# Cross-attention query projection: scratch tiles, operand formation and product order of the Winograd pairs

A Trainium2 kernel in Tile, reviewed for correctness before it was run.

## The reference

~~~python
import math
import jax, jax.numpy as jnp
from jax import lax
import numpy as np
D_MODEL = 1024
BATCH = 1
SEQ = 1024
DEPTH = 1
MEM_LEN = 256
RMS_EPS = 1e-6
SB_HEADS = 16
SB_HEAD_DIM = 64
SB_WIDTH = SB_HEADS * SB_HEAD_DIM
SB_BLOCK = 128
SSM_EXPAND = 2
SSM_INNER = SSM_EXPAND * D_MODEL
SSM_HEAD_DIM = 64
SSM_HEADS = SSM_INNER // SSM_HEAD_DIM
SSM_GROUPS = 4
SSM_STATE = 128
SSM_CONV = 4
SSM_CHUNK = 128
SSM_CONV_DIM = SSM_INNER + 2 * SSM_GROUPS * SSM_STATE
XA_HEADS = 4
XA_HEAD_DIM = D_MODEL // XA_HEADS
FFN_HIDDEN = ((8 * D_MODEL + 767) // 768) * 256
IN_SIZES = (SB_WIDTH, SB_WIDTH, SB_WIDTH, SSM_INNER, SSM_CONV_DIM, SSM_HEADS, D_MODEL, D_MODEL)
IN_WIDTH = 3 * SB_WIDTH + SSM_INNER + SSM_CONV_DIM + SSM_HEADS + 2 * D_MODEL
kernel_name = "hybrid_stickbreak_ssd_gated_block"
def _split(a, sizes):
    idx = tuple(int(i) for i in np.cumsum(sizes)[:-1])
    return jnp.split(a, idx, axis=-1)
def rms_norm(x, g):
    xf = x.astype(jnp.float32)
    y = xf * lax.rsqrt(jnp.mean(xf * xf, axis=-1, keepdims=True) + RMS_EPS)
    return (y * g.astype(jnp.float32)).astype(x.dtype)
def stick_breaking_attention(q, k, v):
    bsz, seq = q.shape[0], q.shape[1]
    qf = jnp.swapaxes(q.astype(jnp.float32), 1, 2) * (SB_HEAD_DIM ** -0.5)
    kf = jnp.swapaxes(k.astype(jnp.float32), 1, 2)
    vf = jnp.swapaxes(v.astype(jnp.float32), 1, 2)
    outs = []
    for blk in range(seq // SB_BLOCK):
        t0 = blk * SB_BLOCK
        t1 = t0 + SB_BLOCK
        z = jnp.einsum('bhtd,bhsd->bhts', qf[:, :, t0:t1], kf[:, :, :t1])
        causal = jnp.arange(t1)[None, :] < (t0 + jnp.arange(SB_BLOCK))[:, None]
        log_1mb = jnp.where(causal, jax.nn.log_sigmoid(-z), 0.0)
        tail = lax.cumsum(log_1mb, axis=3, reverse=True)
        w = jnp.where(causal, jnp.exp(z + tail), 0.0)
        outs.append(jnp.einsum('bhts,bhsd->bhtd', w, vf[:, :, :t1]))
    o = jnp.concatenate(outs, axis=2)
    return jnp.swapaxes(o, 1, 2).reshape(bsz, seq, SB_WIDTH)
def ssd_chunked(x, dt, a, bm, cm):
    b, l, h, p = x.shape
    g, n = bm.shape[2], bm.shape[3]
    e = h // g
    c = l // SSM_CHUNK
    xc = (x * dt[..., None]).reshape(b, c, SSM_CHUNK, g, e, p)
    a_dt = (dt * a).reshape(b, c, SSM_CHUNK, g, e).transpose(0, 1, 3, 4, 2)
    a_cs = jnp.cumsum(a_dt, axis=-1)
    bc = bm.reshape(b, c, SSM_CHUNK, g, n)
    cc = cm.reshape(b, c, SSM_CHUNK, g, n)
    tril = jnp.tril(jnp.ones((SSM_CHUNK, SSM_CHUNK), dtype=bool))
    decay = jnp.exp(jnp.where(tril, a_cs[..., :, None] - a_cs[..., None, :], -jnp.inf))
    cb = jnp.einsum('bclgn,bcsgn->bcgls', cc, bc)
    y_diag = jnp.einsum('bcgls,bcgels,bcsgep->bclgep', cb, decay, xc)
    decay_to_end = jnp.exp(a_cs[..., -1:] - a_cs)
    states = jnp.einsum('bclgn,bcgel,bclgep->bcgepn', bc, decay_to_end, xc)
    chunk_decay = jnp.exp(a_cs[..., -1])
    def step(prev, inp):
        st, dec = inp
        return prev * dec[..., None, None] + st, prev
    init = jnp.zeros((b, g, e, p, n), dtype=states.dtype)
    _, prev_states = lax.scan(step, init, (jnp.moveaxis(states, 1, 0), jnp.moveaxis(chunk_decay, 1, 0)))
    prev_states = jnp.moveaxis(prev_states, 0, 1)
    y_off = jnp.einsum('bclgn,bcgepn,bcgel->bclgep', cc, prev_states, jnp.exp(a_cs))
    return (y_diag + y_off).reshape(b, l, h, p)
def ssd_branch(z, xbc, dt_raw, conv_w, conv_b, dt_bias, a_log, d_skip, g_norm):
    bsz, seq = xbc.shape[0], xbc.shape[1]
    xbc = lax.conv_general_dilated(
        xbc, conv_w[:, None, :].astype(xbc.dtype), window_strides=(1,),
        padding=[(SSM_CONV - 1, 0)], dimension_numbers=('NWC', 'WIO', 'NWC'),
        feature_group_count=SSM_CONV_DIM)
    xbc = jax.nn.silu(xbc.astype(jnp.float32) + conv_b.astype(jnp.float32))
    xs, bm, cm = _split(xbc, (SSM_INNER, SSM_GROUPS * SSM_STATE, SSM_GROUPS * SSM_STATE))
    dt = jax.nn.softplus(dt_raw.astype(jnp.float32) + dt_bias.astype(jnp.float32))
    a = -jnp.exp(a_log.astype(jnp.float32))
    xh = xs.reshape(bsz, seq, SSM_HEADS, SSM_HEAD_DIM)
    y = ssd_chunked(xh, dt, a,
                    bm.reshape(bsz, seq, SSM_GROUPS, SSM_STATE),
                    cm.reshape(bsz, seq, SSM_GROUPS, SSM_STATE))
    y = y + d_skip.astype(jnp.float32)[:, None] * xh
    y = y.reshape(bsz, seq, SSM_INNER) * jax.nn.silu(z.astype(jnp.float32))
    yg = y.reshape(bsz, seq, SSM_GROUPS, SSM_INNER // SSM_GROUPS)
    yg = yg * lax.rsqrt(jnp.mean(yg * yg, axis=-1, keepdims=True) + RMS_EPS)
    return yg.reshape(bsz, seq, SSM_INNER) * g_norm.astype(jnp.float32)
def memory_cross_attention(h, mem_n, w_xq, w_xkv, w_xo):
    bsz, seq = h.shape[0], h.shape[1]
    q = (h @ w_xq).reshape(bsz, seq, XA_HEADS, XA_HEAD_DIM)
    k, v = _split(mem_n @ w_xkv, (D_MODEL, D_MODEL))
    k = k.reshape(bsz, MEM_LEN, XA_HEADS, XA_HEAD_DIM)
    v = v.reshape(bsz, MEM_LEN, XA_HEADS, XA_HEAD_DIM)
    s = jnp.einsum('bshd,bmhd->bhsm', q.astype(jnp.float32), k.astype(jnp.float32)) * (XA_HEAD_DIM ** -0.5)
    p = jax.nn.softmax(s, axis=-1)
    o = jnp.einsum('bhsm,bmhd->bshd', p, v.astype(jnp.float32)).reshape(bsz, seq, D_MODEL)
    return o.astype(h.dtype) @ w_xo
def swiglu(h, w_gu, w_down):
    gate, up = _split(h @ w_gu, (FFN_HIDDEN, FFN_HIDDEN))
    return (jax.nn.silu(gate) * up) @ w_down
def setup_inputs(seed: int = 0) -> dict:
    key = jax.random.key(seed)
    ks = jax.random.split(key, 32)
    f32 = jnp.float32
    def dense(k, shape, fan_in):
        return jax.random.normal(k, shape, f32) * (fan_in ** -0.5)
    def gain(k, shape):
        return 1.0 + 0.02 * jax.random.normal(k, shape, f32)
    dt0 = jnp.exp(jax.random.uniform(ks[5], (DEPTH, SSM_HEADS), f32,
                                     minval=math.log(1e-3), maxval=math.log(1e-1)))
    dt_bias = dt0 + jnp.log(-jnp.expm1(-dt0))
    a_log = jnp.log(jax.random.uniform(ks[6], (DEPTH, SSM_HEADS), f32, minval=1.0, maxval=16.0))
    return {
        "x": jax.random.normal(ks[0], (BATCH, SEQ, D_MODEL), f32),
        "mem": jax.random.normal(ks[1], (BATCH, MEM_LEN, D_MODEL), f32),
        "g_pre_mix": gain(ks[2], (DEPTH, D_MODEL)),
        "w_in": dense(ks[3], (DEPTH, D_MODEL, IN_WIDTH), D_MODEL),
        "conv_w": dense(ks[4], (DEPTH, SSM_CONV, SSM_CONV_DIM), SSM_CONV),
        "conv_b": 0.01 * jax.random.normal(ks[7], (DEPTH, SSM_CONV_DIM), f32),
        "dt_bias": dt_bias,
        "a_log": a_log,
        "d_skip": 1.0 + 0.1 * jax.random.normal(ks[8], (DEPTH, SSM_HEADS), f32),
        "g_ssm_norm": gain(ks[9], (DEPTH, SSM_INNER)),
        "w_br_att": dense(ks[10], (DEPTH, SB_WIDTH, D_MODEL), SB_WIDTH),
        "w_br_ssm": dense(ks[11], (DEPTH, SSM_INNER, D_MODEL), SSM_INNER),
        "w_mix_out": dense(ks[12], (DEPTH, D_MODEL, D_MODEL), D_MODEL),
        "g_post_mix": gain(ks[13], (DEPTH, D_MODEL)),
        "g_pre_xa": gain(ks[14], (DEPTH, D_MODEL)),
        "g_mem": gain(ks[15], (DEPTH, D_MODEL)),
        "w_xq": dense(ks[16], (DEPTH, D_MODEL, D_MODEL), D_MODEL),
        "w_xkv": dense(ks[17], (DEPTH, D_MODEL, 2 * D_MODEL), D_MODEL),
        "w_xo": dense(ks[18], (DEPTH, D_MODEL, D_MODEL), D_MODEL),
        "g_post_xa": gain(ks[19], (DEPTH, D_MODEL)),
        "g_pre_ffn": gain(ks[20], (DEPTH, D_MODEL)),
        "w_gu": dense(ks[21], (DEPTH, D_MODEL, 2 * FFN_HIDDEN), D_MODEL),
        "w_down": dense(ks[22], (DEPTH, FFN_HIDDEN, D_MODEL), FFN_HIDDEN),
        "g_post_ffn": gain(ks[23], (DEPTH, D_MODEL)),
    }
def reference(x, mem, g_pre_mix, w_in, conv_w, conv_b, dt_bias, a_log, d_skip, g_ssm_norm,
              w_br_att, w_br_ssm, w_mix_out, g_post_mix, g_pre_xa, g_mem, w_xq, w_xkv, w_xo,
              g_post_xa, g_pre_ffn, w_gu, w_down, g_post_ffn):
    bsz, seq = x.shape[0], x.shape[1]
    for l in range(DEPTH):
        h = rms_norm(x, g_pre_mix[l])
        q, k, v, z, xbc, dt_raw, ga, gs = _split(h @ w_in[l], IN_SIZES)
        o_att = stick_breaking_attention(
            q.reshape(bsz, seq, SB_HEADS, SB_HEAD_DIM),
            k.reshape(bsz, seq, SB_HEADS, SB_HEAD_DIM),
            v.reshape(bsz, seq, SB_HEADS, SB_HEAD_DIM)).astype(x.dtype)
        o_ssm = ssd_branch(z, xbc, dt_raw, conv_w[l], conv_b[l], dt_bias[l], a_log[l],
                           d_skip[l], g_ssm_norm[l]).astype(x.dtype)
        merged = jax.nn.sigmoid(ga) * (o_att @ w_br_att[l]) + jax.nn.sigmoid(gs) * (o_ssm @ w_br_ssm[l])
        x = x + rms_norm(merged @ w_mix_out[l], g_post_mix[l])
        h = rms_norm(x, g_pre_xa[l])
        mem_n = rms_norm(mem, g_mem[l])
        x = x + rms_norm(memory_cross_attention(h, mem_n, w_xq[l], w_xkv[l], w_xo[l]), g_post_xa[l])
        h = rms_norm(x, g_pre_ffn[l])
        x = x + rms_norm(swiglu(h, w_gu[l], w_down[l]), g_post_ffn[l])
    return x
_drawn_inputs = setup_inputs
def setup_inputs(seed=0):
    import zlib
    import numpy as np
    out = dict(_drawn_inputs(seed))
    spreads = {}
    factors = {'conv_b': 6.044,
     'g_ssm_norm': 4.316,
     'g_post_mix': 3.446,
     'g_pre_xa': 4.465,
     'g_mem': 3.002,
     'g_post_xa': 12.957,
     'g_pre_ffn': 11.753,
     'g_post_ffn': 23.603}
    for name, (base, spread) in spreads.items():
        noise = np.random.default_rng([zlib.crc32(name.encode()), seed]).standard_normal(out[name].shape)
        drawn = base * np.exp(spread * noise) if base else spread * noise
        out[name] = __import__('jax').numpy.asarray(drawn.astype(out[name].dtype))
    for name, factor in factors.items():
        out[name] = (out[name] * factor).astype(out[name].dtype)
    return out
~~~

## The kernel before

This version passed the check below.

Parts that the change does not touch are left out, as marked.

~~~python
from contextlib import ExitStack
import concourse.bass as bass
import concourse.tile as tile
from concourse import mybir
from concourse.masks import make_identity
from concourse._compat import with_exitstack
F32 = mybir.dt.float32
F32R = mybir.dt.float32r
BF16 = mybir.dt.bfloat16
AF = mybir.ActivationFunctionType
ALU = mybir.AluOpType
PSUM = bass.MemoryType.PSUM
DRAM = bass.MemoryType.DRAM
P = 128
S = 1024
D = 1024
KT = D // P
NCH = S // P
HALF = 512
EPS = 1e-6
C_Q, C_K, C_V, C_Z = 0, 1024, 2048, 3072
C_X, C_DT, C_GA = 5120, 8192, 8224
NH, HD = 16, 64
NG, GH = 4, 8
FFN = 2816
NF = FFN // P
ML = 256
FILL_LEFT, FILL_RIGHT = 96, 224
BIG, FAR = 3.0e38, -(2.0 ** 120)
@with_exitstack
def hybrid_block(ctx, tc, a, out, dbg=None):
    nc = tc.nc
    V, A, G, T = nc.vector, nc.scalar, nc.gpsimd, nc.tensor
    def pool(stack, name, bufs=1, space=None, side=None):
# ... lines 35 to 39 left out
        return stack.enter_context(tc.tile_pool(name=name, bufs=bufs, **kw))
    uid = [0]
    def mk(pl, shape, dt, tag, bufs=None):
        uid[0] += 1
        kw = {} if bufs is None else {"bufs": bufs}
        return pl.tile(shape, dt, tag=tag, name=f"{tag}_{uid[0]}", **kw)
    dram = pool(ctx, "scratch", 1, DRAM)
    def scr(name, shape, dt=F32):
        return dram.tile(shape, dt, tag=name, name=name)
# ... lines 49 to 62 left out
    hb_d = [scr(f"hb_d{i}", [P, 4, HALF]) for i in range(2)]
    kT_d = scr("kT_d", [P, KT, ML])
    vx_d = scr("vx_d", [ML, D])
    gu_d = scr("gu_d", [FFN, S])
    x2_d = scr("x2_d", [S, D])
# ... lines 68 to 132 left out
    def rstd_of(ms):
# ... lines 134 to 136 left out
        return r
    def pre_norm(psp, xt, yt, gbc, outs):
        ms = mk(stats, [P, 1], F32, "ms")
        A.activation(yt, xt, AF.Square, scale=D ** -0.5, accum_out=ms)
        V.scalar_tensor_tensor(yt, xt, rstd_of(ms), gbc, ALU.mult, ALU.mult)
        for kh, (hi, lo) in enumerate(outs):
            pt = mk(psp, [P, 4, P], F32, "tr")
            for k in range(4):
                T.transpose(pt[:, k, :], yt[:, (kh * 4 + k) * P:(kh * 4 + k + 1) * P], ident)
# ... lines 146 to 174 left out
    def issue_behind(ins, mark):
        tc.add_manual_dep(ins.ins, mark.ins.name,
                          mybir.DependencyInfo(mybir.DependencyClass.NoSync, mybir.DependencyReason.DATA), reason="order")
    def acc3(ps, w, b, first, last):
        for k in range(4):
            T.matmul(ps, w[0][:, k, :], b[0][:, k, :], start=first and k == 0, stop=False, skip_group_check=True)
            T.matmul(ps, w[0][:, k, :], b[1][:, k, :], start=False, stop=False, skip_group_check=True)
            T.matmul(ps, w[1][:, k, :], b[0][:, k, :], start=False, stop=last and k == 3, skip_group_check=True)
    def winograd_pair(psp, ws, hb, y):
        wa11, ws1, ws2, wa12, ws3, ws4, wa22 = ws
        pa_, pc_ = mk(psp, [P, HALF], F32, "mm"), mk(psp, [P, HALF], F32, "mm")
        acc3(pa_, wa11, hb["b11"], True, False)
        A.activation(y[0][0], pa_, AF.Copy)
        acc3(pc_, ws1, hb["t1"], True, False)
        A.activation(y[1][1], pc_, AF.Copy)
        acc3(pa_, ws2, hb["t2"], False, False)
        A.activation(y[0][1], pa_, AF.Copy)
        pb_ = mk(psp, [P, HALF], F32, "mm")
        acc3(pb_, wa12, hb["b21"], True, True)
        V.tensor_tensor(y[0][0], y[0][0], pb_, ALU.add)
        acc3(pa_, ws3, hb["t3"], False, False)
        V.tensor_tensor(y[1][1], y[1][1], pa_, ALU.add)
        acc3(pc_, ws4, hb["b22"], False, True)
        V.tensor_tensor(y[0][1], y[0][1], pc_, ALU.add)
        acc3(pa_, wa22, hb["t4"], False, True)
        return pa_
    HB = ("b11", "b21", "b22", "t1")
    HT = ("t2", "t3", "t4")
    LATE_GATES = 4
    with ExitStack() as pa:
# ... lines 205 to 248 left out
        with ExitStack() as p1:
# ... lines 250 to 253 left out
            mt4 = pool(p1, "t4mem", 2)
            psp = pool(p1, "ps1", 3, PSUM)
            xts = {}
            def load_x(c):
# ... lines 258 to 277 left out
            def turned(yt, kh):
                pt = mk(psp, [P, 4, P], F32, "tr")
                for k in range(4):
                    T.transpose(pt[:, k, :], yt[:, (kh * 4 + k) * P:(kh * 4 + k + 1) * P], ident)
# ... lines 282 to 287 left out
            def dt_raw(c, q):
                du = mk(mt4, [32, P], F32, "du")
                pdt = mk(psp, [P, HALF], F32, "pdt", bufs=1)
                for k in range(KT):
                    hi, lo = q[k // 4]
# ... lines 293 to 300 left out
            def second_half(c):
# ... lines 302 to 314 left out
                V.tensor_tensor(t2, x22, t1, ALU.subtract)
                q22 = put("b22", c, x22)
                put("t1", c, t1, G)
                V.tensor_tensor(t4_, b21[0], t2, ALU.subtract)
# ... lines 319 to 321 left out
                put("t4", c, t4_, G)
                return lambda: dt_raw(c + 4, (q12, q22))
            def v_out(c, i, x, to):
                A.activation(to, x, AF.Copy)
# ... lines 326 to 362 left out
            for c in range(4):
# ... lines 364 to 369 left out
                if c == 1:
                    columns(psp, "tr", tt, "tc")
                if c > 0:
                    dts_.pop(0)()
# ... lines 374 to 387 left out
        with ExitStack() as p1:
# ... lines 389 to 408 left out
            def dt_chain():
                QT = S // 4
# ... lines 411 to 453 left out
                tied(V.tensor_tensor(key, keep, acs, ALU.subtract))
                for (src, dst), (hi, lo) in zip(((acs, sum_d), (key, key_d)), ((u, e), (rc, q_))):
                    hi, lo = hi.bitcast(F32R), lo.bitcast(F32R)
                    V.tensor_copy(hi, src)
# ... lines 458 to 462 left out
            def token_major(j, c0, put, i0, early=False, beside=()):
# ... lines 464 to 487 left out
                E_ = V if j == 0 else G
# ... lines 489 to 493 left out
                if not early:
                    u = copied(pa_)
                pb_ = bank(1)
                times(pb_, s2, "t2", True, True)
                if not early:
                    times(pa_, b12_, "b21", False, True)
                s4 = b12_
                both(lambda q: G.tensor_tensor(s4[q], b12_[q], s2[q], ALU.subtract))
                for c in range(4):
                    V.tensor_tensor(u[c], u[c], pb_[c], ALU.add)
                pb_ = bank(1)
                times(pb_, s1, "t1", True, False)
                if not early:
                    for c in range(4):
# ... lines 508 to 511 left out
                for c in range(4):
                    w.append(mk(kp, [P, HALF], F32, "zk"))
                    V.tensor_tensor(w[c], u[c], pb_[c], ALU.add)
                times(pb_, s4, "b22", False, True)
                for c in range(4):
                    V.tensor_tensor(w[c], w[c], pa_[c], ALU.add)
                    put(c + 4, i0 + 1, w[c])
                times(pa_, b22_, "t4", False, True)
                for c in range(4):
                    x = mk(kp, [P, HALF], F32, "zk")
                    V.tensor_tensor(x, u[c], pb_[c], ALU.add)
                    put(c + 4, i0, x)
                for c in range(4):
# ... lines 525 to 537 left out
        with ExitStack() as p1:
# ... lines 539 to 543 left out
            dts = mk(pool(p1, "dts"), [P, 2, S // 4], F32, "dts")
            psp = pool(p1, "psx0", 6, PSUM)
            ps1 = pool(p1, "ps1b", 2, PSUM)
            def adjacent(c0):
# ... lines 548 to 551 left out
            def tail(f, acc):
                dst = xs_d[f // 4][:, (f % 4) * P:(f % 4 + 1) * P] if f < 16 else bt_d[f - 16]
                for half in range(2):
                    pt = mk(ps1, [P, HALF], F32, "tr")
                    for c in range(4):
                        cc = half * 4 + c
# ... lines 558 to 593 left out
            def pair(c0, f, fin, npool, beside=()):
                ws = winograd_weights(rp, sfp, swp, adjacent(c0), npool)
                y = [mk(t4, [P, S], F32, "b4") for _ in range(2)]
                ys = [[t[:, 0:HALF], t[:, HALF:S]] for t in y]
                p = winograd_pair(psp, ws, hb, ys)
                while pend:
                    tail(*pend.pop(0))
# ... lines 601 to 609 left out
            def dt_columns():
                for i, dst in enumerate((dtm, acm)):
                    src = dts[:, i]
                    ps = mk(ps1, [P, HALF], F32, "tr")
                    for j in range(2):
                        T.transpose(ps[:, j * P:(j + 1) * P], src[:, j * P:(j + 1) * P], ident)
# ... lines 616 to 642 left out
        with ExitStack() as p2:
# ... lines 644 to 658 left out
            PIN = 8
            FQ = 1
            def dense(c0, evac):
# ... lines 662 to 664 left out
                def part(half, kk):
                    def run():
                        if kk == 0:
                            st["ps"] = mk(psm, [P, HALF], F32, "mm")
                        whi, wlo = st["w"]
                        for k in range(kk * FQ, kk * FQ + FQ):
# ... lines 671 to 678 left out
            def qk_proj(hp):
# ... lines 680 to 703 left out
                def ev_k(ps, half):
# ... lines 705 to 707 left out
                    for j in range(2):
# ... lines 709 to 711 left out
                        if hp > 0:
                            for d, t in zip((kh, kl), parts):
                                for r in range(2):
                                    nc.sync.dma_start(d[r * HD:(r + 1) * HD, sl].bitcast(F32), t[rows_])
# ... lines 716 to 730 left out
            def scores(h, half, tb, ns_):
                def run():
# ... lines 733 to 736 left out
                    L = (b + 1) * P
# ... lines 738 to 748 left out
            LAG = 4
            def values(h, half, ns_):
                st = {}
                ni = 4 * (half + 1)
                def tr(i):
                    t0 = max(0, i - 4 * half)
                    pt = mk(pst, [P, HALF], F32, "tr")
                    for tb in range(t0, 4):
                        T.transpose(pt[:, tb * P:(tb + 1) * P], ns_[tb][:, i * P:(i + 1) * P], ident)
# ... lines 758 to 779 left out
                def step(i):
                    def run():
                        if i < ni:
                            tr(i)
                        if i >= LAG:
                            av(i - LAG)
# ... lines 786 to 803 left out
            NM = 2 * NH
# ... lines 805 to 822 left out
    with ExitStack() as p3:
        AHEAD = 2
# ... lines 825 to 840 left out
        NROW = 2
        HEADS, ONES = (0, 32), 64
# ... lines 843 to 999 left out
        def branch(g, half, f):
# ... lines 1001 to 1003 left out
            fs = slice(f % 4 * P, (f % 4 + 1) * P)
            pb = mk(ps, [P, HALF], F32, "mm", bufs=2)
            for k in range(4):
                mm3(pb, w[:, k, 0, fs], w[:, k, 1, fs], oh[:, k, :], ol[:, k, :], k == 0, k == 3)
            if g == 0:
                A.activation(acc[f][:, sl], pb, AF.Copy)
            else:
                V.tensor_tensor(acc[f][:, sl], acc[f][:, sl], pb, ALU.add)
        mh, mlo = [t.rearrange("p a (k t) -> p (a k) t", t=ML).bitcast(F32R) for t in mem_]
        junk_m = mk(ep, [P, D], BF16, "junkm")
        gm = mk(wr, [P, D], F32, "wraw")
# ... lines 1015 to 1023 left out
        def memory(m, xt):
            for kh in range(2):
                pt = mk(ps, [P, 4, P], F32, "mm", bufs=2)
                for k in range(4):
                    T.transpose(pt[:, k, :], xt[:, (kh * 4 + k) * P:(kh * 4 + k + 1) * P], ident)
# ... lines 1029 to 1031 left out
        def mem_quanta():
            st = {"n": 0}
            def two_loads(src, k):
                i = st["n"] % 2
                st["n"] += 1
                if i == 0:
                    st["room"] = halves().rearrange("p a b t -> p (a b t)")
                raw = mk(wr, [P, D], F32, "wraw")
                nc.sync.dma_start(raw.rearrange("p (k f) -> p k f", k=k), src)
                hi, lo = [st["room"][:, (2 * i + j) * D:(2 * i + j + 1) * D] for j in range(2)]
                hi_sb(hi, raw, "a")
                lo_of(lo, raw, hi)
# ... lines 1044 to 1048 left out
            def kpart(f, q):
                def run():
                    if q == 0:
                        st["p"] = mk(ps, [P, HALF], F32, "mm", bufs=2)
                    for k in range(2 * q, 2 * q + 2):
                        whi, wlo = st["w", f]
                        i = mm3(st["p"][:, :ML], whi[:, k, :], wlo[:, k, :], mh[:, k, :], mlo[:, k, :], k == 0, k == KT - 1)
                        if k == 2 * q and len(marks) > 1:
                            issue_behind(i, marks[-2])
                    if q == 3:
                        o = mk(wr, [P, D], F32, "wraw")[:, :ML]
                        A.activation(o, st["p"][:, :ML], AF.Copy)
                        nc.sync.dma_start(kT_d[:, f, :], o)
                return run
# ... lines 1063 to 1067 left out
            def vpart(n, kk, m):
                def run():
                    if kk == 0:
                        st["pv", m] = mk(ps, [P, HALF], F32, "mm", bufs=2)
                    for r in range(2):
                        k = 2 * kk + r
# ... lines 1074 to 1097 left out
        NQ = len(mq)
# ... lines 1099 to 1101 left out
        MEM_SPAN = 8
        NN = NG * NCH
# ... lines 1104 to 1148 left out
    with ExitStack() as p4:
# ... lines 1150 to 1167 left out
                sl = slice(half * HALF, (half + 1) * HALF)
                t = mk(t2 if k % 2 else ol_, [P, HALF], F32, "m2")
                nc.sync.dma_start(t, o_d[k * P:(k + 1) * P, sl])
                hi_sb(oh[k][:, sl], t, "a")
                lo_of(ol[k][:, sl], t, oh[k][:, sl])
        for f in range(KT):
            if f + 1 < KT:
                ws[f + 1] = branch_weights(f + 1)
            whi, wlo = ws.pop(f)
            for half in range(2):
                sl = slice(half * HALF, (half + 1) * HALF)
                gs = mk(t2, [P, HALF], F32, "m2")
                nc.sync.dma_start(gs, g_d[D + f * P:D + (f + 1) * P, sl])
                ga = mk(t2, [P, HALF], F32, "m2")
                nc.sync.dma_start(ga, g_d[f * P:(f + 1) * P, sl])
                G.tensor_tensor(acc[f][:, sl], acc[f][:, sl], gs, ALU.mult)
                pb = mk(ps, [P, HALF], F32, "mm")
                for k in range(KT):
                    mm3(pb, whi[:, k, :], wlo[:, k, :], oh[k][:, sl], ol[k][:, sl], k == 0, k == KT - 1)
                V.tensor_tensor(ga, ga, pb, ALU.mult)
                V.tensor_tensor(acc[f][:, sl], acc[f][:, sl], ga, ALU.add)
        wmix = big_weight(wbig, a["w_mix_out"][0])
    AFTER_M, AFTER_O = 5, 5
    marks = []
    def out_proj(half, act, w, t4, psp, x_src, x_dst, gpost, gpre, nxt):
        wh, wl = w
        for ci in range(4):
            c = half * 4 + ci
            cs = slice(ci * P, (ci + 1) * P)
            xt = mk(t4, [P, D], F32, "x4")
            nc.sync.dma_start(xt, x_src[c * P:(c + 1) * P, :])
            pb = mk(psp, [P, D], F32, "p2")
            for k in range(KT):
                ah, al = act[k // 4]
                for n in range(2):
                    ns = slice(n * HALF, (n + 1) * HALF)
                    mm3(pb[:, ns], ah[:, k % 4, cs], al[:, k % 4, cs], wh[k][:, ns], wl[k][:, ns], k == 0, k == KT - 1)
            yt = mk(t4, [P, D], F32, "x4")
            ms = mk(stats, [P, 1], F32, "ms")
            order = [A.activation(yt, pb, AF.Square, scale=D ** -0.5, accum_out=ms)]
            rs = rstd_of(ms)
            V.scalar_tensor_tensor(yt, pb, rs, gpost, ALU.mult, ALU.mult)
            order.append(V.tensor_tensor(xt, xt, yt, ALU.add))
            order.append(nc.sync.dma_start(x_dst[c * P:(c + 1) * P, :], xt))
            marks.append(order)
            pre_norm(psp, xt, yt, gpre, [(hi[:, :, cs], lo[:, :, cs]) for hi, lo in nxt])
    wq = pool(ctx, "wq", 2)
    px = ExitStack()
    h2 = pool(px, "h2", 8)
    xt4 = ExitStack()
    t4 = pool(xt4, "t4x", 3)
    psx = ExitStack()
    psp = pool(psx, "psx", 2, PSUM)
    def quad(pl, tag):
        return [tuple(mk(pl, [P, 4, HALF], F32R, tag) for _ in range(2)) for _ in range(2)]
    def wq_load(rawp, tag, src, rb=None, eng=None):
        raw = mk(rawp, [P, KT, P], F32, tag, rb)
        nc.sync.dma_start(raw, src)
        hi = mk(wq, [P, KT, P], F32R, "qhi")
        lo = mk(wq, [P, KT, P], F32R, "qlo")
        hi_sb(hi, raw, eng)
        lo_of(lo, raw, hi)
        return hi, lo
    def behind(marks):
        st = ExitStack()
        for m in marks:
            st.enter_context(tc.issue_after(m.ins))
        return st
    def proj(w, act):
        pq = mk(psp, [P, HALF], F32, "mm")
        for k in range(KT):
            hi, lo = act[k // 4]
            mm3(pq, w[0][:, k, :], w[1][:, k, :], hi[:, k % 4, :], lo[:, k % 4, :], k == 0, k == KT - 1)
        return pq
    with ExitStack() as q1:
        gpool = pool(q1, "gx")
        gpost, gpre = load_gain(gpool, "g_post_mix"), load_gain(gpool, "g_pre_xa")
        mg = []
        for half in range(2):
            sl = slice(half * HALF, (half + 1) * HALF)
            mg.append(quad(h2, "h2"))
            for k in range(KT):
                hi, lo = mg[half][k // 4]
                hi_sb(hi[:, k % 4, :], acc[k][:, sl], "a")
                lo_of(lo[:, k % 4, :], acc[k][:, sl], hi[:, k % 4, :])
        hx = [quad(accp, "a8")]
        out_proj(0, mg[0], wmix, t4, psp, x_in, x2_d, gpost, gpre, hx[0])
        hx.append(quad(h2, "h2"))
        out_proj(1, mg[1], wmix, t4, psp, x_in, x2_d, gpost, gpre, hx[1])
        with behind(marks[AFTER_M]):
            wqs = [wq_load(wbig, "wraw", colblock(a["w_xq"][0], f * P), 2, "a") for f in range(2)]
    pre = [proj(wqs[f], hx[0]) for f in range(2)]
    x1.close()
    with ExitStack() as q2:
        qp = pool(q2, "qp", side="right")
        kp = pool(q2, "kp", side="right")
        pr0 = pool(q2, "prob0", 2, side="right")
        pw = ExitStack()
        swq = pool(pw, "swq", 2, side="right")
        sfq = pool(pw, "sfq", 4, side="right")
        txq = pool(pw, "txq", 2, side="right")
        qT = [mk(qp, [P, S], F32, f"qT{f}") for f in range(KT)]
        kT = mk(kp, [P, KT, ML], F32, "kT")
        vh, vl = [], []
        nc.sync.dma_start(kT, kT_d)
        for f in range(2):
            A.activation(qT[f][:, 0:HALF], pre[f], AF.Copy)
        for f in range(2):
            A.activation(qT[f][:, HALF:S], proj(wqs[f], hx[1]), AF.Copy)
        q11, q21 = hx[0]
        q12, q22 = hx[1]
        u1, u2, u3 = [tuple(mk(pl, [P, 4, HALF], F32R, tag) for _ in range(2))
                      for pl, tag in ((h2, "h2"), (h2, "h2"), (txq, "txq"))]
        def summed(o, pair, k):
            V.tensor_tensor(o, pair[0][:, k, :].bitcast(F32), pair[1][:, k, :].bitcast(F32), ALU.add)
            return o
        def parts(t, pair, k):
            hi_sb(pair[0][:, k, :], t, "a")
            lo_of(pair[1][:, k, :], t, pair[0][:, k, :])
        def room(f, k):
            return qT[f + k // 2][:, (k % 2) * HALF:(k % 2 + 1) * HALF]
        def sf_tile():
            return mk(sfq, [P, 4, P], F32, "sf")
        d1 = []
        for k in range(4):
            d1.append(sf_tile().rearrange("p a b -> p (a b)"))
            summed(d1[k], q11, k)
            summed(room(6, k), q12, k)
            V.tensor_tensor(d1[k], room(6, k), d1[k], ALU.subtract)
            parts(d1[k], u1, k)
        for k in range(4):
            x = summed(room(4, k), q22, k)
            V.tensor_tensor(room(6, k), x, room(6, k), ALU.subtract)
            V.tensor_tensor(x, x, d1[k], ALU.subtract)
            parts(x, u2, k)
        for k in range(4):
            parts(room(6, k), u3, k)
        u4 = tuple(mk(h2, [P, 4, HALF], F32R, "h2") for _ in range(2))
        for k in range(4):
            x = sf_tile().rearrange("p a b -> p (a b)")
            summed(x, q21, k)
            V.tensor_tensor(x, x, room(4, k), ALU.subtract)
            parts(x, u4, k)
        slots = [(swq, "swq"), (swq, "swq"), (wq, "qhi"), (wq, "qlo"), (wq, "qhi"), (wq, "qlo")]
        nslot = [0]
        ready = []
        def pair_weights(f):
            r0, r1 = [mk(t4, [P, 4, 2, P], F32, "x4") for _ in range(2)]
            for r, kh in ((r0, 0), (r1, 1)):
                nc.sync.dma_start(r.rearrange("p k b n -> p k (b n)"),
                                  a["w_xq"][0][kh * HALF:(kh + 1) * HALF, f * P:(f + 2) * P].rearrange("(k p) n -> p k n", p=P))
            a11, a21, a12, a22 = r0[:, :, 0], r0[:, :, 1], r1[:, :, 0], r1[:, :, 1]
            sums = {}
            def operand(i):
                if i == 1:
                    sums[1] = sf_tile()
                    G.tensor_tensor(sums[1], a21, a22, ALU.add)
                elif i == 2:
                    sums[2] = sf_tile()
                    G.tensor_tensor(sums[2], sums[1], a11, ALU.subtract)
                elif i == 4:
                    sums[4] = sf_tile()
                    G.tensor_tensor(sums[4], a11, a21, ALU.subtract)
                elif i == 5:
                    sums[5] = sf_tile()
                    G.tensor_tensor(sums[5], a12, sums[2], ALU.subtract)
                return sums[i] if i in sums else {0: a11, 3: a12, 6: a22}[i]
            def run(i):
                t = operand(i)
                pl, tag = slots[nslot[0] % len(slots)]
                nslot[0] += 1
                w = mk(pl, [P, 2, 4, P], F32R, tag)
                hi_sb(w[:, 0], t, "a")
                lo_of(w[:, 1], t, w[:, 0])
                ready.append((w[:, 0], w[:, 1]))
            return [lambda i=i: run(i) for i in range(7)]
        splits = []
        for f in (2, 4, 6):
            splits += [(f, i) for i in range(7)]
        made = {}
        def ahead(n):
            while splits and len(ready) < n:
                f, i = splits.pop(0)
                if f not in made:
                    made[f] = pair_weights(f)
                made[f][i]()
        def query_pair(f):
            y = [[qT[f + b][:, h * HALF:(h + 1) * HALF] for h in range(2)] for b in range(2)]
            def prod(ps, b, first, last):
                ahead(len(slots) - 1)
                acc3(ps, ready.pop(0), b, first, last)
            pa_, pc_ = mk(psp, [P, HALF], F32, "mm"), mk(psp, [P, HALF], F32, "mm")
            prod(pa_, q11, True, False)
            A.activation(y[0][0], pa_, AF.Copy)
            prod(pc_, u1, True, False)
            A.activation(y[1][1], pc_, AF.Copy)
            prod(pa_, u2, False, False)
            A.activation(y[0][1], pa_, AF.Copy)
            pb_ = mk(psp, [P, HALF], F32, "tr")
            prod(pb_, q21, True, True)
            V.tensor_tensor(y[0][0], y[0][0], pb_, ALU.add)
            prod(pa_, u3, False, False)
            V.tensor_tensor(y[1][1], y[1][1], pa_, ALU.add)
            prod(pc_, q22, False, True)
            V.tensor_tensor(y[0][1], y[0][1], pc_, ALU.add)
            prod(pa_, u4, False, True)
            A.activation(y[1][0], pa_, AF.Copy)
        sc = 256.0 ** -0.5
        prob = {}
        def soft(half, h):
            pt = prob[half, h] = mk(pr0 if 4 * half + h in (0, 1, 6, 7) else prp[0], [P, 4, ML], F32, "prob")
            mx = mk(stats, [P, 4], F32, "mx", bufs=4)
            sm_ = mk(stats, [P, 4], F32, "sm", bufs=4)
            pscr = mk(psp, [P, 4, ML], F32, "p2")
            for ci in range(4):
                cs = slice((half * 4 + ci) * P, (half * 4 + ci + 1) * P)
                for k in range(2):
                    T.matmul(pscr[:, ci, :], qT[2 * h + k][:, cs], kT[:, 2 * h + k, :], start=k == 0, stop=k == 1)
            V.tensor_reduce(mx, pscr, mybir.AxisListType.X, ALU.max)
            V.tensor_scalar(mx, mx, -sc, None, ALU.mult)
            for ci in range(4):
                A.activation(pt[:, ci, :], pscr[:, ci, :], AF.Exp, scale=sc, bias=mx[:, ci:ci + 1], accum_out=sm_[:, ci:ci + 1])
            V.reciprocal(sm_, sm_)
            V.tensor_tensor(pt, pt, sm_.unsqueeze(2).to_broadcast([P, 4, ML]), ALU.mult)
        pT = {}
        def turn_(half, h):
            for mt in range(2):
                pt = mk(psp, [P, HALF], F32, "tr")
                for ci in range(4):
                    T.transpose(pt[:, ci * P:(ci + 1) * P], prob[half, h][:, ci, mt * P:(mt + 1) * P], ident)
                hi, lo = mk(pp, [P, HALF], F32R, "pTh"), mk(pp, [P, HALF], F32R, "pTl")
                A.activation(hi, pt, AF.Copy)
                V.tensor_tensor(lo, pt, hi.bitcast(F32), ALU.subtract)
                pT[half, h, mt] = hi, lo
        def mix(half, h, out):
            for d in range(2):
                kk = 2 * h + d
                po = mk(psp, [P, HALF], F32, "mm")
                for mt in range(2):
                    mm3(po, vh[mt][:, kk * P:(kk + 1) * P], vl[mt][:, kk * P:(kk + 1) * P], *pT[half, h, mt], mt == 0, mt == 1)
                hi, lo = out[kk // 4]
                A.activation(hi[:, kk % 4, :], po, AF.Copy)
                V.tensor_tensor(lo[:, kk % 4, :], po, hi[:, kk % 4, :].bitcast(F32), ALU.subtract)
        query_pair(2)
        soft(0, 0)
        query_pair(4)
        soft(0, 1)
        query_pair(6)
        pw.close()
        prp = [pool(q2, "prob", 4, side="right")]
        pp = pool(q2, "pp", 4, side="right")
        for h in (2, 3):
            soft(0, h)
        ox = [quad(h2, "h2"), quad(h2, "h2")]
        for m in range(2):
            t = mk(t4, [P, D], F32, "x4")
            nc.sync.dma_start(t, vx_d[m * P:(m + 1) * P, :])
            vh.append(mk(wq, [P, D], F32R, "qhi"))
            vl.append(mk(wq, [P, D], F32R, "qlo"))
            hi_sb(vh[m], t, "a")
            lo_of(vl[m], t, vh[m])
        steps = [(half, h) for half in range(2) for h in range(4)]
        turn_(0, 0)
        for i, (half, h) in enumerate(steps):
            if half == 0:
                soft(1, h)
            if i + 1 < len(steps):
                turn_(*steps[i + 1])
            mix(half, h, ox[half])
    with ExitStack() as q3:
        gpool = pool(q3, "gx3")
        wbig = pool(q3, "wbigB", 8, side="right")
        wxo = big_weight(wbig, a["w_xo"][0], 2)
        gpost, gpre = load_gain(gpool, "g_post_xa"), load_gain(gpool, "g_pre_ffn")
        hf = [quad(accp, "a8")]
        out_proj(0, ox[0], wxo, t4, psp, x2_d, x3_d, gpost, gpre, hf[0])
        hf.append(quad(h2, "h2"))
        out_proj(1, ox[1], wxo, t4, psp, x2_d, x3_d, gpost, gpre, hf[1])
        with behind(marks[NCH + AFTER_O]):
            wgu = [wq_load(wbig, "wraw", colblock(a["w_gu"][0], c0), 2, "a") for c0 in (0, FFN)]
        pre = [proj(w, hf[0]) for w in wgu]
    xt4.close()
    psx.close()
    w_gu, w_dn = a["w_gu"][0], a["w_down"][0]
    NSTD = 2
    q6 = ExitStack()
    fdp = pool(q6, "fd0", 1, side="right")
    with ExitStack() as q4:
        rp = pool(q4, "rawf", 3, side="right")
        sfp = pool(q4, "fsf", 3, side="right"), pool(q4, "fsf4", 1, side="right")
        swp = pool(q4, "fsw", 7, side="right")
        t2 = pool(q4, "t2f", 6, side="right")
        tx = pool(q4, "tx", 2, side="right")
        psp = pool(q4, "psf", 8, PSUM)
        def gated(f, half, gate, up):
            sg = mk(t2, [P, HALF], F32, "t2")
            A.activation(sg, gate, AF.Sigmoid)
            V.tensor_tensor(sg, sg, gate, ALU.mult)
            V.tensor_tensor(sg, sg, up, ALU.mult)
            nc.sync.dma_start(gu_d[f * P:(f + 1) * P, half * HALF:(half + 1) * HALF], sg)
        def standard(f):
            ws = wgu if f == 0 else [wq_load(rp, "wr", colblock(w_gu, c0 + f * P)) for c0 in (0, FFN)]
            for half in range(2):
                gate, up = pre if f == half == 0 else [proj(w, hf[half]) for w in ws]
                gated(f, half, gate, up)
        b11, b21 = hf[0]
        b12, b22 = hf[1]
        t1, t2_, t3 = [tuple(mk(pl, [P, 4, HALF], F32R, tag) for _ in range(2))
                       for pl, tag in ((h2, "h2"), (h2, "h2"), (tx, "tx"))]
        def whole(pair, k, eng):
            t = mk(t2, [P, HALF], F32, "t2")
            eng.tensor_tensor(t, pair[0][:, k, :].bitcast(F32), pair[1][:, k, :].bitcast(F32), ALU.add)
            return t
        def split(t, pair, k):
            hi_sb(pair[0][:, k, :], t, "a")
            lo_of(pair[1][:, k, :], t, pair[0][:, k, :])
        def combos(k):
            x11, x12, x22 = [whole(b, k, V) for b in (b11, b12, b22)]
            V.tensor_tensor(x11, x12, x11, ALU.subtract)
            split(x11, t1, k)
            V.tensor_tensor(x12, x22, x12, ALU.subtract)
            split(x12, t3, k)
            V.tensor_tensor(x22, x22, x11, ALU.subtract)
            split(x22, t2_, k)
        for f in range(NSTD):
            standard(f)
            if f == 0:
                for k in range(4):
                    combos(k)
        t4n = tuple(mk(h2, [P, 4, HALF], F32R, "h2") for _ in range(2))
# ... lines 1498 to 1502 left out
        def strassen(f):
# ... lines 1504 to 1506 left out
            y = [[mk(t2, [P, HALF], F32, "t2"), mk(t2, [P, HALF], F32, "t2")], [None, mk(t2, [P, HALF], F32, "t2")]]
            p = winograd_pair(psp, winograd_weights(rp, sfp, swp, loads), hw, y)
            gated(f, 0, y[0][0], p)
            gated(f, 1, y[0][1], y[1][1])
# ... lines 1511 to 1529 left out
    with q6, ExitStack() as q5:
        NB, NO, NS = 4, 6, 5
# ... lines 1532 to 1535 left out
        junk = mk(pool(q5, "junkd"), [P, HALF], BF16, "junkd")
        psp = pool(q5, "psd", 4, PSUM)
        yac_ = [mk(accp, [P, 2, D], F32, "a8") for _ in range(4)]
        yac = [yac_[c // 2][:, c % 2, :] for c in range(NCH)]
        bank = [0]
        def banks():
            bank[0] ^= 1
            return [mk(psp, [P, HALF], F32, "dn" + "ab"[bank[0]]) for _ in range(4)]
        def rows(t, f, n=1):
            return t[f * P:(f + n) * P, :].rearrange("(j p) s -> p j s", p=P)
# ... lines 1546 to 1560 left out
        def group(fs, first, last=False):
            raws = []
            for f in fs:
                raws.append((mk(rw, [P, 2, S], F32, "gr"), mk(rw, [P, 2, D], F32, "dr")))
                for r, src in zip(raws[-1], (gu_d, w_dn)):
                    if first:
                        nc.sync.dma_start(r[:, 0, 0:HALF], src[f * P:(f + 1) * P, 0:HALF])
                    else:
                        nc.sync.dma_start(r, rows(src, f, 2))
            if first:
                for f, rs in zip(fs, raws):
                    for r, src in zip(rs, (gu_d, w_dn)):
                        nc.sync.dma_start(r[:, 0, HALF:], src[f * P:(f + 1) * P, HALF:])
                        nc.sync.dma_start(r[:, 1, :], src[(f + 1) * P:(f + 2) * P, :])
# ... lines 1575 to 1579 left out
            E_ = V if first else G
# ... lines 1581 to 1642 left out
            product(pa_, "1", True, False, [(0, 0)])
            pc_ = banks()
            product(pc_, "5", True, False, [(1, 1)])
            product(pa_, "6", False, False, [(0, 1)])
            if last:
                product(pc_, "3", False, True, [(0, 1)], lambda c: None)
            else:
                product(pc_, "3", False, True, [(0, 1)])
            if last:
                x_load(0, "gr")
                x_load(1, "dr")
            product(pa_, "7", False, False, [(1, 1)])
            pb_ = banks_of(bank[0])
            if not last:
                product(pb_, "2", True, True, [(0, 0)])
                product(pa_, "4", False, True, [(1, 0)])
                return
            product(pb_, "2", True, True, [(0, 0)], finish)
            x_load(2, "dr")
            x_load(3, "dr")
            pb_ = banks_of(bank[0])
            def corner(c):
                plain(pb_[c], ends, 4 + c, 1, True, True)
                y = yac[4 + c][:, HALF:]
                V.tensor_tensor(y, y, pb_[c], ALU.add)
                squared(4 + c, 1, G)
            ops = [operands(i, "4") for i in range(len(fs))]
# ... lines 1670 to 1674 left out
        def banks_of(b):
            return [mk(psp, [P, HALF], F32, "dn" + "ab"[b]) for _ in range(4)]
        gpost = load_gain(gpool, "g_post_ffn")
        ends, xts = [], {}
# ... lines 1679 to 1709 left out
        def end_load():
            r2 = mk(rw, [P, 2, S], F32, "gr"), mk(rw, [P, 2, D], F32, "dr")
            for r, src in zip(r2, (gu_d, w_dn)):
                nc.sync.dma_start(r, rows(src, 20, 2))
            for i in range(2):
# ... lines 1715 to 1724 left out
_INS = ["x", "mem", "g_pre_mix", "w_in", "conv_w", "conv_b", "dt_bias", "a_log", "d_skip", "g_ssm_norm",
        "w_br_att", "w_br_ssm", "w_mix_out", "g_post_mix", "g_pre_xa", "g_mem", "w_xq", "w_xkv", "w_xo",
        "g_post_xa", "g_pre_ffn", "w_gu", "w_down", "g_post_ffn"]
def kernel(**inputs):
# ... lines 1729 to 1735 left out
    for name in _INS:
        v = _np.ascontiguousarray(inputs[name])
        arrays[f"in_{name}_dram"] = v
        args[name] = nc.dram_tensor(f"in_{name}_dram", v.shape, _mybir.dt.from_np(v.dtype), kind="ExternalInput").ap()
    out = nc.dram_tensor("out_0_dram", (1, S, D), F32, kind="ExternalOutput").ap()
# ... lines 1741 to 1745 left out
~~~

## The change

The change takes pressure off the small `sf` pool in the query projection. The `d1` differences move into the still idle `prob` tiles, and `u4` is formed in place in the room that holds `u2`. It also reorders the seven products of each feature pair so that those with raw weight blocks and raw activations (`q11`, `q21`, `q22`) come first. Weight sums and the `u` operands are then needed later, and TensorE can start while they are still being built. `query_pair` folds the partial sums into `qT` in the new order.

~~~diff
--- before.py
+++ after.py
@@ -1289,9 +1289,11 @@
         def sf_tile():
             return mk(sfq, [P, 4, P], F32, "sf")
         d1 = []
         for k in range(4):
-            d1.append(sf_tile().rearrange("p a b -> p (a b)"))
+            if k % 2 == 0:
+                t = mk(pr0, [P, 4, ML], F32, "prob").rearrange("p (a b) m -> p a (b m)", a=2)
+            d1.append(t[:, k % 2])
             summed(d1[k], q11, k)
             summed(room(6, k), q12, k)
             V.tensor_tensor(d1[k], room(6, k), d1[k], ALU.subtract)
             parts(d1[k], u1, k)
@@ -1303,11 +1305,11 @@
         for k in range(4):
             parts(room(6, k), u3, k)
         u4 = tuple(mk(h2, [P, 4, HALF], F32R, "h2") for _ in range(2))
         for k in range(4):
-            x = sf_tile().rearrange("p a b -> p (a b)")
-            summed(x, q21, k)
-            V.tensor_tensor(x, x, room(4, k), ALU.subtract)
+            x = room(4, k)
+            for t, op in zip(q21, (ALU.subtract, ALU.add)):
+                V.tensor_tensor(x, t[:, k, :].bitcast(F32), x, op)
             parts(x, u4, k)
         slots = [(swq, "swq"), (swq, "swq"), (wq, "qhi"), (wq, "qlo"), (wq, "qhi"), (wq, "qlo")]
         nslot = [0]
         ready = []
@@ -1342,9 +1344,9 @@
                 ready.append((w[:, 0], w[:, 1]))
             return [lambda i=i: run(i) for i in range(7)]
         splits = []
         for f in (2, 4, 6):
-            splits += [(f, i) for i in range(7)]
+            splits += [(f, i) for i in (0, 3, 6, 1, 2, 4, 5)]
         made = {}
         def ahead(n):
             while splits and len(ready) < n:
                 f, i = splits.pop(0)
@@ -1355,22 +1357,25 @@
             y = [[qT[f + b][:, h * HALF:(h + 1) * HALF] for h in range(2)] for b in range(2)]
             def prod(ps, b, first, last):
                 ahead(len(slots) - 1)
                 acc3(ps, ready.pop(0), b, first, last)
-            pa_, pc_ = mk(psp, [P, HALF], F32, "mm"), mk(psp, [P, HALF], F32, "mm")
+            pa_ = mk(psp, [P, HALF], F32, "mm")
             prod(pa_, q11, True, False)
             A.activation(y[0][0], pa_, AF.Copy)
-            prod(pc_, u1, True, False)
-            A.activation(y[1][1], pc_, AF.Copy)
-            prod(pa_, u2, False, False)
-            A.activation(y[0][1], pa_, AF.Copy)
             pb_ = mk(psp, [P, HALF], F32, "tr")
             prod(pb_, q21, True, True)
             V.tensor_tensor(y[0][0], y[0][0], pb_, ALU.add)
+            pb_ = mk(psp, [P, HALF], F32, "tr")
+            prod(pb_, q22, True, True)
+            A.activation(y[0][1], pb_, AF.Copy)
+            pc_ = mk(psp, [P, HALF], F32, "mm")
+            prod(pc_, u1, True, True)
+            A.activation(y[1][1], pc_, AF.Copy)
+            V.tensor_tensor(y[0][1], y[0][1], pc_, ALU.add)
+            prod(pa_, u2, False, False)
+            V.tensor_tensor(y[0][1], y[0][1], pa_, ALU.add)
             prod(pa_, u3, False, False)
             V.tensor_tensor(y[1][1], y[1][1], pa_, ALU.add)
-            prod(pc_, q22, False, True)
-            V.tensor_tensor(y[0][1], y[0][1], pc_, ALU.add)
             prod(pa_, u4, False, True)
             A.activation(y[1][0], pa_, AF.Copy)
         sc = 256.0 ** -0.5
         prob = {}
~~~

## The check

The check is the build for the chip, then a run in the instruction-level simulator with its race detector on. The run must end, and the outputs must be finite and agree with the reference within bounds. The ways it can end:

A. it passes
B. a data race: two accesses to the same memory (SBUF, PSUM or DRAM) that nothing orders, a PSUM bank conflict among them
C. a semaphore race: a wait that different increments can meet, or an increment or clear that is not ordered with a wait and can change what the wait sees
D. deadlock or hang: instructions wait on each other for ever, whether the build finds the cycle, the simulator stops, or the run times out
E. NaN or inf turns up in an output or on the way
F. wrong values: finite, but they differ from the reference by more than the check allows
G. a read of memory that was never written or still holds another tile's data, or an access out of bounds
H. the build refuses the kernel: no space, an operand or instruction that the hardware rules do not allow, or a check of the builder such as low-precision accumulation
I. the chip stops the program with an error

## The review, before the run

**Pairing of weights and operands (least trust).** Weights reach `prod` through a FIFO. `ahead` appends in the order of `splits`, and `ready.pop(0)` takes the oldest. The call in `query_pair` names only the activation operand, so the index list and the seven calls must agree.

With `for i in (0, 3, 6, 1, 2, 4, 5)` the weights arrive as a11, a12, a22, s1, s2, s3, s4. Here s1 = a21+a22, s2 = s1−a11, s3 = a11−a21 and s4 = a12−s2. The new calls take q11, q21, q22, u1, u2, u3, u4.

| call | weight now | weight before |
|---|---|---|
| `q11` | a11 | a11 |
| `q21` | a12 | a12 |
| `q22` | **a22** | s4 |
| `u1` | s1 | s1 |
| `u2` | s2 | s2 |
| `u3` | s3 | s3 |
| `u4` | **s4** | a22 |

The algebra does not allow that exchange. The operands are u1 = q12−q11, u2 = q22−u1, u3 = q22−q12 and u4 = q21−u2.

- For `y[0][1]`, a11·q11 + s2·u2 + s1·u1 = a11·q12 + (a21+a22−a11)·q22. The required result is a11·q12 + a12·q22, so the missing term is exactly s4·q22. The code supplies a22·q22 and ends with a11·q12 + (a21+2·a22−a11)·q22, in which a12 is absent.
- For `y[1][0]`, U3 must be completed by a22·u4. The code adds s4·u4 through `prod(pa_, u4, False, True)`.
- `y[0][0]` and `y[1][1]` use unchanged pairings and stay right.

No line of the diff redefines `operand`: `{0: a11, 3: a12, 6: a22}` and `sums[5] = a12 - sums[2]` stand as before. Index 5 could not simply be third either, since it needs `sums[2]`, which is made at index 2.

The damage covers f = 2, 4, 6, that is heads 1 to 3. Even feature blocks are wrong for tokens 512–1023 and odd blocks for tokens 0–511. The errors are as large as the queries. With gains near 4.5 and 3 the scores spread over about ±13, so softmax picks other memory rows. `g_post_xa` near 13 then carries the change into the residual. Softmax subtracts its maximum, so everything stays finite.

**`d1` in `pr0`.** Two `[P, 4, ML]` tiles are viewed as `[P, 2, 512]`, and `t[:, k % 2]` gives 512 columns, which is the right shape. Both tiles live until `V.tensor_tensor(x, x, d1[k], ALU.subtract)`. `soft(0, 0)` asks for the third `prob` tile later in code order, so two slots suffice. Safe.

**`u4` in place.** The loop computes x = hi − u2, then x = lo + x, which is q21 − u2. `parts(x, u2, k)` read the room earlier, and Tile orders the overwrite after those reads. `query_pair(4)` writes `qT[4]` and `qT[5]` later and is tracked too. Safe.

**PSUM.** `psx` has two slots each of `tr` (1 bank), `mm` (1 bank) and `p2` (2 banks), which makes 8 banks. `pa_` and `pc_` fill the two `mm` slots and the two `pb_` tiles fill `tr`. The Trainium skill's PSUM page says a starting matmul clears the written bits of its own bank. `pa_` has a bank to itself, so starts in `pb_` and `pc_` leave its running sum alone. Reading `pa_` mid-group is ordered by Tile and was done before.

**Weight slots and deadlock.** At most five weights are queued ahead over six slots. `sums` uses four `sf` tiles per pair against `sfq` with 4 buffers, and 1 → 2 → 5 is still made in that order. `pair_weights(4)` is called only after all seven operands of f = 2 are emitted, so three `x4` slots are enough. No cycle.

**Uninitialised reads and dtypes.** `y[0][1]` is written by `A.activation(y[0][1], pb_, AF.Copy)` before both additions. The F32R tiles are read through `.bitcast(F32)`, as elsewhere in the kernel. Safe.

Chances: A 2%, B 0.5%, C 0.3%, D 1%, E 0.5%, F 94%, G 0.5%, H 1%, I 0.2%.

Forecast: F

## The result

The version gave wrong values.

~~~text
output 0 (1, 1024, 1024): relative error 1.252e+00 (under 2e-2 is asked for); farthest at (0, 628, 270): -73.24317932128906 for 102.87457275390625
~~~

## Why

**The fault.** In `query_pair`, the weights and activations of a pair meet by position only. `ahead` appends split weights in the order of `splits`. `prod` takes the oldest with `ready.pop(0)`, and the call itself names only the activation. The change permutes both sequences, and the two permutations disagree.

The line `splits += [(f, i) for i in (0, 3, 6, 1, 2, 4, 5)]` delivers a11, a12, a22, s1, s2, s3, s4. These follow from `operand`: s1 = a21 + a22, s2 = s1 − a11, s3 = a11 − a21, s4 = a12 − s2. The new calls consume q11, q21, q22, u1, u2, u3, u4.

In the version that passed, s4 met q22 and a22 met u4. Now `prod(pb_, q22, True, True)` pops a22 and `prod(pa_, u4, False, True)` pops s4. The other five pairs are unchanged.

**The arithmetic.** The code sums a22·q22 + s1·u1 + a11·q11 + s2·u2 into `y[0][1]`. With u1 = q12 − q11 and u2 = q22 − u1 this is a11·q12 + (a21 + 2·a22 − a11)·q22. The right value is a11·q12 + a12·q22, so the error is (a22 − s4)·q22.

In the same way `y[1][0]` is off by (s4 − a22)·u4, where u4 = q21 − q22 + q12 − q11. `y[0][0]` and `y[1][1]` come out right.

If blocks are taken as independent and equal in size, the weight factor a21 + 2·a22 − a11 − a12 contributes √7, against √2 for a correct query. The first error is then about 1.9 times the query. The second, with four terms in u4, is about 3.7 times.

This happens in `query_pair(2)`, `query_pair(4)` and `query_pair(6)`. Even blocks are wrong for tokens 512–1023 and odd blocks for tokens 0–511. Each of heads 1 to 3 uses one even and one odd block, so every token gets wrong scores in three of four heads.

The softmax stays finite. `g_post_xa`, with its factor near 13, carries the wrong mixture into the residual, and the feed-forward part follows. That agrees with a finite output at relative error 1.252 and a large difference at (0, 628, 270).

**Repair.** None is shown. One is to restore the old `splits` line together with the old body of `query_pair`. That brings back the pairing of the version that passed. With the other two hunks kept it is not run.

A repair nearer to the change, also not run, uses the order `(0, 3, 1, 2, 5, 4, 6)`. After `prod(pa_, u2, False, False)`, and before the existing addition of `pa_`, it then places:
- the second `pb_` allocation and `prod(pb_, q22, True, True)`;
- `A.activation(y[0][1], pb_, AF.Copy)`;
- the addition of `pc_` into `y[0][1]`.

The calls then run q11, q21, u1, u2, q22, u3, u4 against a11, a12, s1, s2, s4, s3, a22. Swapping indices 5 and 6 in the new list alone would not work. `sums[5]` reads `sums[2]`, which would not exist yet.

Either repair corrects the products themselves. The `d1` move into `pr0` and the in-place `u4` have nothing to do with the fault. By reading, the `d1` move gives the same values as before, and the in-place `u4` gives the same values up to fp32 rounding, since it subtracts u2 before it adds the low part.

**Not settled.** One error figure does not isolate the blocks. Every token is affected, so the position of the farthest element proves little. No run clears the other two hunks on their own.

## On a chip

Yes, a chip would form the same wrong products, and nothing in the mispairing itself would raise an error. It was not run on a chip. The mispairing is fixed in the emitted instructions and involves no timing; this rests on the code alone.

## The review in hindsight

The review was right. The deciding step was to expand the FIFO order and the call order side by side, giving the rows "`q22` | **a22** | s4" and "`u4` | **s4** | a22". It then carried the first mismatch through to a closed form, a11·q12 + (a21+2·a22−a11)·q22, in which a12 is missing. That excluded a harmless reordering.

It also checked that `operand` was unchanged and that index 5 could not be made third, so nothing elsewhere in the change compensated. It followed the error through softmax and `g_post_xa` to finite wrong values, which settled F over E.

One small flaw: "The errors are as large as the queries" understates them. Under an independence estimate they are about 1.9 and 3.7 times the queries. The forecast does not depend on this.

## What to carry to other kernels

When two sequences are paired only by position, as with a FIFO of prepared weights consumed by a list of calls, any reordering must be checked by writing both sequences out in full. In a Strassen or Winograd scheme, a raw block does not necessarily multiply a raw block: here a22 belongs to u4 and s4 to q22. Expand each output block symbolically after the change, because a swapped pair can leave shapes, slots and ordering intact, as here, and then shows only as wrong values.
